# A change to a kernel

A Trainium2 kernel in raw Bass. Each change is traced through the code before it is run; then its result is given, and at the end why.

## The inputs

From the reference program:

~~~python
D_MODEL = 1024
BATCH = 1
SEQ = 256
DEPTH = 2
HEAD_DIM = 64
NSA_HEADS = 8
NSA_GROUPS = 2
CMP_BLOCK = 32
CMP_STRIDE = 16
CMP_HIDDEN = 256
SEL_BLOCK = 64
SEL_TOPK = 8
NSA_WINDOW = 512
SWA_HEADS = 8
SWA_GROUPS = 2
SWA_WINDOW = 128
FOX_HEADS = 8
FOX_GATE_BIAS = 3.0
Q_BLOCK = 128
REL_BUCKETS = 32
REL_MAX_DIST = 128
D_FF = 2816
N_BRANCH = 3
LN_EPS = 1e-5
DN_ALPHA = (2 * DEPTH) ** 0.25
DN_BETA = (8 * DEPTH) ** -0.25
W_A = NSA_HEADS * HEAD_DIM
KV_A = NSA_GROUPS * HEAD_DIM
W_B = SWA_HEADS * HEAD_DIM
KV_B = SWA_GROUPS * HEAD_DIM
W_C = FOX_HEADS * HEAD_DIM
D_IN = W_A + 6 * KV_A + 3 * NSA_HEADS + W_B + 2 * KV_B + 3 * W_C + FOX_HEADS
N_MIXERS = 2
SSD_D_INNER = 2 * D_MODEL
SSD_HEAD_DIM = 64
SSD_N_HEADS = SSD_D_INNER // SSD_HEAD_DIM
SSD_N_GROUPS = 4
SSD_HEADS_PER_GROUP = SSD_N_HEADS // SSD_N_GROUPS
SSD_D_STATE = 128
SSD_D_CONV = 4
SSD_CHUNK = 128
SSD_CONV_DIM = SSD_D_INNER + 2 * SSD_N_GROUPS * SSD_D_STATE
ATT_HEAD_DIM = 64
ROPE_THETA = 500000.0
def setup_inputs(seed=0):
    out = dict(first_inputs(seed))
    for name, value in second_inputs(seed + 1).items():
        if name != "x":
            out[name + "_2"] = value
    return out
def setup_inputs(seed=0):
    import zlib
    import numpy as np
    out = dict(_drawn_inputs(seed))
    spreads = {}
    factors = {'cmp_pe_k': 28.302,
     'cmp_pe_v': 5.167,
     'swa_sinks': 7.675,
     'fox_b_f': 39.64,
     'b_gate': 51.826,
     'ssd_conv_b_2': 3.151,
     'ssd_d_2': 30.103,
     'ssd_norm_w_2': 5.033,
     'moe_b_router_group_2': 18.366,
     'moe_b_router_expert_2': 6.492}
    for name, (base, spread) in spreads.items():
        noise = np.random.default_rng([zlib.crc32(name.encode()), seed]).standard_normal(out[name].shape)
        drawn = base * np.exp(spread * noise) if base else spread * noise
        out[name] = jnp.asarray(drawn.astype(out[name].dtype))
    for name, factor in factors.items():
        out[name] = (out[name] * factor).astype(out[name].dtype)
    return out
~~~

## The kernel

This version passes the check below. Parts that the changes do not touch are left out, as marked.

~~~python
from contextlib import ExitStack, contextmanager
import numpy as np
import concourse.bass as bass
from concourse import mybir
F32 = mybir.dt.float32
F32R = mybir.dt.float32r
I32 = mybir.dt.int32
ALU = mybir.AluOpType
ACT = mybir.ActivationFunctionType
AX = mybir.AxisListType.X
P = 128
D = 1024
S = 256
KT = D // P
TT = S // P
DEPTH = 2
HD = 64
# ... lines 18 to 20 left out
CHUNK = 256
EXPERTS = 32
HIDDEN = 512
ALPHA = (2 * DEPTH) ** 0.25
# ... lines 25 to 32 stand in the diff
UNITS = 3
UNIT = SLOT // 2
ARENA = 14192
# ... lines 36 to 41 left out
SLOTS = 64
class Signal:
    def __init__(self, sem, credit=0):
        self.sem = sem
# ... lines 46 to 50 left out
    def at(self, n):
        return self.base + n
class Chain:
    def __init__(self, sem):
        self.sem = sem
# ... lines 56 to 60 left out
class WeightStream:
    def __init__(self, ring, landed, used):
        self.ring = ring
        self.extra = None
        self.landed = landed
        self.used = used
        self.used_total = 0
        self.loads = []
        self.value = []
# ... lines 70 to 80 stand in the diff
        pos = len(self.loads)
        self.total[key] += 16 * len(loads)
        self.loads.append(loads)
        self.value.append(self.total[key])
        self.key.append(key)
        self.before.append(self.last[key] if key < RING else None)
        if key < RING and loads:
            self.last[key] = pos
        return pos
    def add(self, *loads):
        return self.enter(len(self.loads) % RING, loads)
    def direct(self, *loads):
        pos = self.add(*loads)
        self.freed(pos)
        return pos
    def freed(self, pos):
        self.used_total += 1
        self.release[pos] = (self.used, self.used_total)
    def align(self, place):
        while len(self.loads) % RING != place:
            self.add()
    def turns(self, source, n):
# ... lines 103 to 116 stand in the diff
    def issue(self, sp, upto):
        for pos in range(self.issued, min(upto, len(self.loads))):
            if self.before[pos] is not None and self.loads[pos]:
                sem, value = self.release[self.before[pos]]
                sp.wait_ge(sem, value)
            for into, src in self.loads[pos]:
                sp.dma_start(into(self.slot(pos)), src).then_inc(self.landed[self.key[pos]], 16)
        self.issued = max(self.issued, upto)
    def ready(self, eng, pos):
        eng.wait_ge(self.landed[self.key[pos]], self.value[pos])
class Units:
    def __init__(self, stream, upper, split, done):
        self.stream = stream
        self.upper_done = upper
        self.split = split
        self.done = done
# ... lines 133 to 135 left out
    def add(self, pos, cut, shape, last=False):
# ... lines 137 to 141 left out
    def part(self, n, which):
# ... lines 143 to 149 left out
    def upper(self, act, n):
        if n >= self.limit:
            return
        pos, cut, _ = self.all[n]
        self.stream.ready(act, pos)
        if n >= UNITS:
            act.wait_ge(self.done, n - UNITS + 1)
        act.activation(self.part(n, 0), cut(self.stream.slot(pos)), ACT.Copy).then_inc(self.upper_done, 1)
    def lower(self, dve, n):
        if n >= self.limit:
            return
        pos, cut, _ = self.all[n]
        dve.wait_ge(self.upper_done, n + 1)
        dve.tensor_tensor(self.part(n, 1), cut(self.stream.slot(pos)), self.part(n, 0).bitcast(F32), ALU.subtract).then_inc(self.split, 1)
def cols8(ap):
    return ap.rearrange("p (k n) -> p k n", k=8)
def rows4(ap):
    return ap.rearrange("p (k n) -> p k n", k=4)
def rows2(ap):
    return ap.rearrange("p (k n) -> p k n", k=2)
# ... lines 170 to 184 left out
def feature_products(c, pe, n, out, fresh=False):
# ... lines 186 to 188 left out
    for k in range(KT):
        if fresh and k % 4 == 0:
            pe.wait_ge(c.x_parts.sem, c.x_parts.at(k // 4 - 1))
# ... lines 192 to 209 left out
def parts_done(c, last):
    return [[(c.acc.sem, c.acc.at(1)), (c.acc.sem, c.acc.at(2))], [(c.acc.sem, c.acc.at(3)), (c.units.done, last + 1)]]
# ... lines 212 to 214 left out
    for half in halves:
# ... lines 216 to 223 left out
class DenseCounts:
    def __init__(self, c, l):
# ... lines 226 to 228 left out
        self.h_full = c.counted(f"dense_hidden_full_{l}").sem
# ... lines 230 to 233 left out
class PackedCounts:
    def __init__(self, c, l):
# ... lines 236 to 239 left out
        self.xe = sem("tokens_ready")
        self.hid_full = sem("hidden_products_full")
        self.sg_full = sem("silu_full")
        self.h_full = sem("hidden_full")
# ... lines 244 to 280 left out
        self.ps = c.counted("router_logits_in_psum")
# ... lines 282 to 301 left out
class Core:
    def __init__(self, nc, ctx, a, out):
# ... lines 304 to 306 left out
        self.counts = []
        self.ctx = ctx
        def sb(name, shape, dtype=F32):
# ... lines 310 to 315 stand in the diff
        self.ident = sb("ident", [P, P])
        self.ones = sb("ones", [P, P])
        self.zeros = sb("zeros", [P, 512])
# ... lines 319 to 321 left out
        self.normT = sb("norm_params_transposed", [P, NORMS * 2 * KT])
        self.norms_done = 0
        self.taken = 0
        self.etaken = 0
        self.ps = ctx.enter_context(nc.psum_tensor("ps", [P, 8, 512], F32))
        self.scratch = nc.dram_tensor("bias_scratch", [16, 512], F32, kind="Internal").ap()
        self.over = ctx.enter_context(nc.sbuf_tensor("slots_overrun", [1, 1], I32))
        self.lent = 0
# ... lines 330 to 338 left out
        self.h_full = self.counted("hidden_full")
        self.stat = self.counted("variance_ready")
        self.std = self.counted("std_ready")
# ... lines 342 to 347 left out
        self.x_parts = self.counted("xT_parts_ready")
# ... lines 349 to 362 left out
        self.dve_chain = Chain(ctx.enter_context(nc.semaphore("vector_chain")))
        self.act_chain = Chain(ctx.enter_context(nc.semaphore("scalar_chain")))
        self.dense = [DenseCounts(self, l) for l in range(DEPTH)]
        self.packed = [PackedCounts(self, l) for l in range(DEPTH)]
        self.heads = HeadCounts(self)
        self.proj = ProjCounts(self)
# ... lines 369 to 375 stand in the diff
                     ("weight_upper_parts_ready", "weight_parts_ready", "weight_unit_products_done")]
        self.units = Units(self.stream, *unit_sems)
        self.units_scope = None
        self.open_units()
        ctx.callback(self.close_units)
        self.open_arena()
        ctx.callback(self.close_arena)
    def open_units(self):
        self.units_scope = ExitStack()
        self.units.parts = self.units_scope.enter_context(self.nc.sbuf_tensor(f"weight_parts_{self.lent}", [P, UNITS, 2, UNIT], F32R))
    def close_units(self):
        self.units_scope.close()
    def open_arena(self, size=ARENA):
        self.arena_scope = ExitStack()
        self.arena = self.arena_scope.enter_context(self.nc.sbuf_tensor(f"arena_{self.lent}", [P, size], F32))
        self.arena_size = size
        self.taken = 0
# ... lines 393 to 399 left out
    def beside_arena(self, name, words):
        self.close_arena()
        with self.nc.sbuf_tensor(f"{name}_{self.lent}", [P, words], F32R) as rounded:
# ... lines 403 to 406 left out
    def over_arena(self, words):
        size = self.arena_size
        self.close_arena()
        with self.nc.sbuf_tensor(f"rounded_in_arena_{self.lent}", [P, words], F32R) as rounded:
# ... lines 411 to 413 left out
    def counted(self, name, credit=0):
        s = Signal(self.ctx.enter_context(self.nc.semaphore(name)), credit)
# ... lines 416 to 425 left out
    def take(self, n):
        v = self.arena[:, self.taken:self.taken + n]
        self.taken += n
        assert self.taken <= self.arena_size, self.taken
        return v
    def etake(self, n):
        v = self.E[:, self.etaken:self.etaken + n]
        self.etaken += n
        assert self.etaken <= 17 * 384
        return v
def window(view, offset, dims):
    return bass.AP(view.tensor, view.offset + offset, [view.ap[0]] + dims)
def setup_stage(c):
    nc, a, ps, block = c.nc, c.a, c.ps, c.block
    c.taken = 0
# ... lines 441 to 489 left out
    def _(dve):
        dve.memset(c.ones[:, :], 1.0)
        for at, weight in ((2, 1.0), (3, 0.5)):
# ... lines 493 to 499 left out
        ins.then_inc(c.x_parts.sem, 2)
# ... lines 501 to 516 left out
def flip_bias_stage(c):
# ... lines 518 to 521 left out
    def _(pe):
        pe.wait_ge(c.x_parts.sem, c.x_parts.at(0))
# ... lines 524 to 551 left out
def ffn_stage(c, plan, load_norm, load_first=None):
    ps, s, block = c.ps, c.stream, c.block
# ... lines 554 to 556 left out
    with ExitStack() as scope:
        def sb(name, shape, dtype=F32R):
            return scope.enter_context(c.nc.sbuf_tensor(f"{name}_{c.lent}", shape, dtype))
        h_parts = [sb(f"hidden_{part}", [P, 2, S]) for part in ("upper", "lower")]
        hid = [sb(f"hidden_{b}", [P, S], F32) for b in range(2)]
# ... lines 562 to 571 left out
        def _(pe):
            def hidden(n, half):
                m = 2 * n + half
                if m >= 4:
                    pe.wait_ge(c.h_full.sem, c.h_full.at(m - 3))
                for side in range(2):
                    feature_products(c, pe, U[6 * n + 2 * half + side], ps[:, 4 + m % 4, side * S:(side + 1) * S], fresh=(m == 0 and side == 0))
            def down(n, half, t, sides=(0, 1)):
                u = U[6 * n + 4 + half]
                w = c.units.both(u)
                if t == 0 and sides[0] == 0:
                    pe.wait_ge(c.units.split, u + 1)
                    pe.wait_ge(c.h_full.sem, c.h_full.at(2 * n + half + 1))
# ... lines 585 to 605 left out
        def _(act):
            for n in range(CHUNKS):
                for u in range(6):
                    if u in (1, 3):
                        m = 2 * n + u // 2
                        act.wait_ge(c.units.done, U[6 * n + u] + 1)
                        if m >= 2:
                            act.wait_ge(c.h_full.sem, c.h_full.at(m - 1))
# ... lines 614 to 621 left out
        def _(dve):
            for n in range(CHUNKS):
                for u in range(6):
                    if u in (1, 3):
# ... lines 626 to 629 left out
                        dve.tensor_tensor(hid[m % 2][:, :], up, sg[m % 2][:, :], ALU.mult).then_inc(c.h_hi.sem, c.h_hi.one())
                        dve.wait_ge(c.h_hi.sem, c.h_hi.at(m + 1))
                        dve.tensor_tensor(h_parts[1][:, j, :], hid[m % 2][:, :], h_parts[0][:, j, :].bitcast(F32),
                                          ALU.subtract).then_inc(c.h_full.sem, c.h_full.one())
                    if 6 * n + u < 6 * CHUNKS - 2:
                        c.units.lower(dve, U[6 * n + u] + UNITS)
    c.open_arena()
    done = parts_done(c, U[-1])
    c.next_stage()
    return done, [U[-2] + UNITS, U[-1] + UNITS]
def norm_loader(c, gamma, beta):
    def load(act):
        act.dma_start(c.norm[:, 0, :], gamma.partition_broadcast(P)).then_inc(c.norm_loaded.sem, 16)
        act.dma_start(c.norm[:, 1, :], beta.partition_broadcast(P)).then_inc(c.norm_loaded.sem, 16)
        c.norm_loaded.issued += 32
    return load
def norm_stage(c, weight, done, last=False, lead=(), upto=0):
    nc, ps, block = c.nc, c.ps, c.block
    scratch = c.tiny[:, 64:112]
    stats = scratch[:, 0:24].rearrange("p (t h n) -> p t h n", t=2, h=2)
    mv = scratch[:, 24:28].rearrange("p (t n) -> p t n", t=2)
    st = scratch[:, 28:36].rearrange("p (t n) -> p t n", t=2)
    gT = c.normT[:, c.norms_done * 2 * KT:(c.norms_done + 1) * 2 * KT]
    c.norms_done += 1
    xT = c.xT_raw
    eps = c.tiny[:, 2:3] if weight == 1.0 else c.tiny[:, 3:4]
# ... lines 656 to 669 left out
    def _(dve):
# ... lines 671 to 680 left out
        def scales(t):
            dve.wait_ge(c.stat.sem, c.stat.at(t + 1))
            dve.wait_ge(c.std.sem, c.std.at(t + 1))
# ... lines 684 to 686 left out
        def finished(t):
# ... lines 688 to 690 left out
            dve.wait_ge(c.std.sem, c.std.at(t + 1))
# ... lines 692 to 696 left out
        def raw(t):
            dve.wait_ge(c.xT_ps.sem, c.xT_ps.at(2 * t + 1))
            for k in range(4):
                dst, src = out_of_psum(t, k)
                ins = dve.tensor_scalar(dst, src, gT[:, k:k + 1], gT[:, KT + k:KT + k + 1], ALU.mult, ALU.add)
            ins.then_inc(c.xT_dve.sem, c.xT_dve.one())
        def lower(n):
# ... lines 704 to 708 left out
            if t == 1:
                ins.then_inc(c.x_parts.sem, c.x_parts.one())
# ... lines 711 to 735 left out
    def _(act):
        def deviation(t):
            act.wait_ge(c.stat.sem, c.stat.at(t + 1))
            act.activation(st[:, t, 1:2], mv[:, t, 1:2], ACT.Sqrt, bias=eps).then_inc(c.std.sem, c.std.one())
# ... lines 740 to 744 left out
        def raw(t):
            act.wait_ge(c.xT_ps.sem, c.xT_ps.at(2 * t + 2))
            for k in range(4, KT):
                dst, src = out_of_psum(t, k)
                ins = act.activation(dst, src, ACT.Identity, scale=gT[:, k:k + 1], bias=gT[:, KT + k:KT + k + 1])
# ... lines 750 to 752 left out
            sig = (c.xT_dve, c.xT_act)[h]
            act.wait_ge(sig.sem, sig.at(t + 1))
            act.activation(half(c.xTp[0], t, h), half(xT, t, h), ACT.Copy).then_inc(c.xT_hi.sem, c.xT_hi.one())
        deviation(0)
        if not last:
            normed(0)
            for n in lead[0:1]:
                c.units.upper(act, n)
        deviation(1)
        if not last:
            normed(1, (0,))
            raw(0)
# ... lines 765 to 769 left out
            for n in lead[1:]:
# ... lines 771 to 795 left out
        for which, op in ((0, ALU.mult), (1, ALU.add)):
# ... lines 797 to 802 left out
def keep_clock(c, pe, columns, bank=7):
# ... lines 804 to 806 left out
class MixPlan:
    def __init__(self, c, l):
        s, a = c.stream, c.a
        w = a["w_in"][l]
        def pair(c0, i):
            def part(g, h):
                lo, src = (2 * h + g) * HD, c0 + 256 * g + (2 * i + h) * HD
# ... lines 814 to 832 left out
        def head_pairs(w, r):
            def part(g):
# ... lines 835 to 841 left out
    c.taken = 0
# ... lines 843 to 882 left out
def mix_projection_stage(c, plan, b, l):
    nc, s, a, ps, block = c.nc, c.stream, c.a, c.ps, c.block
# ... lines 885 to 890 left out
    COMPRESS, DECAYS, TURN, CLOSE = 5, 6, 7, 9
    units = [plan.cmp, [plan.gf]] + plan.kv + plan.pairs + plan.kc + plan.vc
    s.release[plan.cw2] = (K.cmp_ps.sem, K.cmp_ps.at(3))
    def bank(g):
# ... lines 895 to 898 left out
    def _(sp):
        sp.wait_ge(c.x_parts.sem, c.x_parts.at(0))
        for dst, src in with_small:
            sp.dma_start(dst, src).then_inc(c.small.sem, 16)
# ... lines 903 to 907 left out
    def _(pe):
# ... lines 909 to 924 left out
        def decays():
            pe.wait_ge(K.log_f.sem, K.log_f.at(2))
            for t in range(TT):
                mm = pe.matmul(ps[0:72, 2, 0:S], b["lf"][:, t, :], c.tri[:, t, :], start=(t == 0), stop=(t == 1))
                if t == 0:
                    mm.then_inc(s.used, 4)
# ... lines 931 to 1081 left out
    def __init__(self, acc, k, values, bias, first=True, last=True, cmp=False, sink=None, fox=None, gate=None):
# ... lines 1083 to 1086 left out
        self.first = first
        self.last = last
# ... lines 1089 to 1105 left out
def heads_stage(c, plan, b, l, load_norm, rounded):
    nc, s, ps = c.nc, c.stream, c.ps
# ... lines 1108 to 1111 left out
    BR_BANKS = (7, 6, 4, 5)
    def part(tile, slot):
        at, n = SLOTS_AT[slot]
# ... lines 1115 to 1123 left out
    if True:
# ... lines 1125 to 1129 left out
        def _(pe):
# ... lines 1131 to 1225 left out
            for g in range(24):
                br, f = g // 8, g % 8
                bank = BR_BANKS[g % 4]
# ... lines 1229 to 1315 left out
        def _(dve):
# ... lines 1317 to 1327 left out
            def probs(n):
                p = pairs[n]
                least, total, rate = b["least"][n % 2], b["sums"][n % 2], b["rates"][n % 2]
# ... lines 1331 to 1429 left out
    done = parts_done(c, plan.out[-1])
# ... lines 1431 to 1434 left out
def token_mix(c, plan, l, load_norm):
    rounded = c.over_arena(20 * S)
# ... lines 1437 to 1487 left out
        self.std = proj.kept_dve
# ... lines 1489 to 1495 left out
def ssd_programs(c, plan, load_norm, rounded, over):
    nc, s, ps, a = c.nc, c.stream, c.ps, c.a
    K = c.ssd
    c.taken = 0
    c.etaken = 0
# ... lines 1501 to 1512 left out
    var, std, rstd, dtT = [c.take(S) for _ in range(4)]
# ... lines 1514 to 1526 left out
    y_parts = [over[:, at:at + 16 * S].rearrange("p (i n) -> p i n", i=16) for at in (16 * S, 0)]
    if True:
# ... lines 1529 to 1638 left out
        def _(act):
            ch = c.act_chain
            def conv_group(q):
                first = tile(4 * q)
                act.wait_ge(K.conv.sem, K.conv.at(4 * q + 4))
                act.activation(xbc[:, first:first + 4, :], xbc[:, first:first + 4, :], ACT.Silu).then_inc(K.conv_act.sem, K.conv_act.one())
            def deviation(g):
                act.wait_ge(K.var.sem, K.var.at(g + 1))
                act.activation(std, var, ACT.Sqrt).then_inc(K.std.sem, K.std.one())
# ... lines 1648 to 1653 left out
            def upper_rows(g):
                act.wait_ge(K.normed.sem, K.normed.at(g + 1))
                act.activation(y_parts[0][:, 4 * g:4 * g + 4, :], zT[:, 4 * g:4 * g + 4, :], ACT.Copy).then_inc(K.y_upper.sem, K.y_upper.one())
# ... lines 1657 to 1727 left out
        def _(dve):
# ... lines 1729 to 1749 left out
            def variance(g):
                dve.wait_ge(K.sq_ps.sem, K.sq_ps.at(g + 1))
                if g:
                    dve.wait_ge(K.std.sem, K.std.at(g))
                dve.tensor_scalar(var, ps[:, SQ_BANK, 0:S], 1.0 / 512, 1e-5, ALU.mult, ALU.add).then_inc(K.var.sem, K.var.one())
            def normed(g):
                dve.wait_ge(K.std.sem, K.std.at(g + 1))
# ... lines 1757 to 1762 left out
            def lower_rows(g):
                dve.wait_ge(K.y_upper.sem, K.y_upper.at(g + 1))
                v = zT[:, 4 * g:4 * g + 4, :]
                dve.tensor_tensor(y_parts[1][:, 4 * g:4 * g + 4, :], v, y_parts[0][:, 4 * g:4 * g + 4, :].bitcast(F32), ALU.subtract).then_inc(K.y_lower.sem, K.y_lower.one())
# ... lines 1767 to 1769 left out
            dve.wait_ge(c.x_parts.sem, c.x_parts.at(0))
# ... lines 1771 to 1848 left out
    done = parts_done(c, plan.out[-1])
# ... lines 1850 to 1852 left out
def every(v, first, step):
    return v[:, first:first + step * (P - 1) + 1:step]
class MoePlan:
    def __init__(self, c, l):
        s, a = c.stream, c.a
        s.align(RING - 1)
# ... lines 1859 to 1866 stand in the diff
        self.source = source
# ... lines 1868 to 1882 stand in the diff
    return done
def moe_programs(c, plan, l, load_norm, rounded):
# ... lines 1885 to 1891 stand in the diff
    at = [0]
    def rtake(n):
        v = rounded[:, at[0]:at[0] + n]
# ... lines 1895 to 1905 stand in the diff
    iota = c.router_small[:, 0:SLOTS + 1]
    first = c.router_small[:, SLOTS + 1:SLOTS + 37]
    bias = c.router_small[:, SLOTS + 37 + 36 * l:SLOTS + 73 + 36 * l]
# ... lines 1909 to 1912 left out
    start = c.taken
# ... lines 1914 to 1916 left out
    eg = c.take(8).rearrange("p (t n) -> p t n", t=2)
    e32 = c.take(64).rearrange("p (t n) -> p t n", t=2)
    o1 = c.take(64).rearrange("p (t n) -> p t n", t=2)
# ... lines 1920 to 1935 stand in the diff
    LOGITS, COUNTS, TURNED, MOST = 0, 1, 2, 3
    FIRST_BANKS, LATER_BANKS = ((4, 5), (0, 1)), ((4, 5), (4, 5))
    def over(v, t_step, n):
# ... lines 1939 to 1947 left out
        b = (FIRST_BANKS if m == 0 else LATER_BANKS)[half]
        return ps[:, b[0]:b[0] + 2, :]
    if True:
# ... lines 1951 to 1963 stand in the diff
            def gather(m, half):
                pe.wait_ge(K.chosen, m + 1)
                if m == 0:
                    pe.wait_ge(c.x_split.sem, c.x_split.at(2))
                else:
                    pe.wait_ge(K.xe, 2 * m + half)
                o = gathered_banks(m, half).rearrange("p b (k n) -> p (b k) n", k=2)
                for k in range(4):
                    f = (4 * half + k) * P
                    for t in range(TT):
                        for part in range(2):
                            mm = pe.matmul(o[:, k, :], x_parts[part][:, t, f:f + P], chosen[:, t, :],
# ... lines 1976 to 1978 left out
            pe.wait_ge(R.split.sem, R.split.at(1))
            for k in range(KT):
                if k % 4 == 0:
                    pe.wait_ge(c.x_parts.sem, c.x_parts.at(k // 4 - 1))
# ... lines 1983 to 1985 left out
            m.then_inc(R.ps.sem, R.ps.one())
            pe.wait_ge(R.kept.sem, R.kept.at(1))
# ... lines 1988 to 2004 left out
            pe.wait_ge(c.aux_dve.sem, c.aux_dve.at(6))
            for t in range(TT):
                pe.transpose(ps[0:64, TURNED, t * P:(t + 1) * P], slots[:, t, :, :].rearrange("p r n -> p (r n)"), c.ident[:, :])
# ... lines 2008 to 2017 stand in the diff
                        pe.wait_ge(K.xe, 2 * m + half + 1)
                        for w in range(2):
                            if half == 0 and i:
                                pe.wait_ge(K.y[w], i)
                            for k in range(4):
                                for e in range(2):
                                    q = 4 * half + 2 * w + e
# ... lines 2025 to 2031 stand in the diff
                def scatter(i):
                    pe.wait_ge(K.back, 2 * i + 2)
                    if i == 0:
                        pe.wait_ge(c.aux_dve.sem, c.aux_dve.at(8))
                        pe.wait_ge(K.xe, 2)
                    for half in range(2):
                        pe.wait_ge(K.y[half], i + 1)
                        for t in range(TT):
                            for part in range(2):
                                mm = pe.matmul(ps[:, 2 * t + half, :], back[:, t * P:(t + 1) * P], y_parts[part][:, half * 512:(half + 1) * 512],
                                               start=(i == 0 and part == 0), stop=(i == TURNS - 1 and part == 1))
                            if i == TURNS - 1:
# ... lines 2044 to 2046 left out
                def transpose_hidden(i):
                    pe.wait_ge(K.h_full, i + 1)
                    for j in range(4):
                        mm = pe.transpose(ps[:, 6, j * PAIR:(j + 1) * PAIR], every(h, j // 2 * CHUNK + j % 2, 2), c.ident[:, :])
                        if j == 0:
                            mm.then_inc(s.used, 1)
# ... lines 2053 to 2057 left out
                def down(i):
                    pe.wait_ge(K.hT_full, i + 1)
                    pe.wait_ge(K.back, 2 * i + 2)
                    for half in range(2):
                        for kk in range(4):
                            for e in range(2):
                                q = 8 + 2 * (kk // 2) + e
# ... lines 2065 to 2071 stand in the diff
                            mm.then_inc(K.y0_ps, 1)
                for i in range(TURNS):
                    hidden(i)
                    if i:
# ... lines 2076 to 2078 left out
                    if i < TURNS - 2:
                        gather(i // 2 + 1, i % 2)
                    down(i)
                scatter(TURNS - 1)
            def dense():
                pe.wait_ge(c.aux_dve.sem, c.aux_dve.at(8))
                pe.wait_ge(K.xe, 2)
                for t in range(TT):
                    for k in range(KT):
                        m = pe.transpose(ps[:, 4 + 2 * t + k // 4, k % 4 * P:(k % 4 + 1) * P], every(c.x[:, t, :], k // 4 * 512 + k % 4, 4), c.ident[:, :])
                m.then_inc(DN.xT_ps, 1)
# ... lines 2090 to 2115 stand in the diff
                                                  w[:, kk, half * 512:(half + 1) * 512], start=False, stop=False)
                                    if n == 0 and kk == 0 and t == 0 and half == 0:
# ... lines 2118 to 2123 stand in the diff
        @block.scalar
        def _(act):
            def tokens_out(m, half):
                act.wait_ge(K.gathered, 2 * m + half + 1)
                act.activation(xe[m % 2][:, 4 * half:4 * half + 4, :], gathered_banks(m, half).rearrange("p b (k n) -> p (b k) n", k=2), ACT.Copy
                               ).then_inc(K.xe, 1)
            s.ready(act, plan.router)
            act.activation(w_router[0], cols8(s.slot(plan.router))[:, :, 0:36], ACT.Copy).then_inc(R.hi.sem, R.hi.one())
            act.wait_ge(R.ps.sem, R.ps.at(1))
            act.activation(lgT[0:36, :], ps[0:36, LOGITS, 0:S], ACT.Copy).then_inc(R.kept.sem, R.kept.one())
# ... lines 2134 to 2144 left out
            def packed():
                for i in range(TURNS):
                    act.wait_ge(K.hid_full, i + 1)
                    if i:
                        act.wait_ge(K.h_full, i)
                    act.activation(sgp, ps[:, 6, :], ACT.Silu).then_inc(K.sg_full, 1)
                    act.wait_ge(K.hT_ps, i + 1)
                    act.activation(hT, ps[:, 6, :].rearrange("p (j n) -> p j n", j=4), ACT.Copy).then_inc(K.hT_full, 1)
                    if i < TURNS - 2:
                        tokens_out(i // 2 + 1, i % 2)
                    for half in range(2):
# ... lines 2156 to 2160 left out
                        else:
                            act.wait_ge(s.used, used0 + TURN * (i + 1))
                        act.activation(y_parts[0][:, half * 512:(half + 1) * 512], ps[:, 7 - half, :], ACT.Identity, scale=gate[:, 0:1]
                                       ).then_inc(K.y_hi[half], 1)
            def dense():
                act.wait_ge(c.aux_dve.sem, c.aux_dve.at(8))
                act.dma_start(c.gates_dram[l], gT[0:32, :]).then_inc(DN.gates_stored, 16)
                act.wait_ge(DN.gates_stored, 16)
                with act.Fori(0, TURNS) as i:
                    act.wait_ge(DN.up_gated, i * 2 * BODY + 2 * BODY)
                    act.dma_start(gates_turn.rearrange("p (e n) -> p e n", e=2), c.gates_dram[l, bass.ds(i * 2, 2), :].partition_broadcast(P)).then_inc(DN.gates_landed, 16)
                    for m in range(2 * BODY):
                        act.wait_ge(DN.hid_full, i * 2 * BODY + m + 1)
                        act.wait_ge(DN.h_full, i * 2 * BODY + m + 3)
                        act.activation(sg[m % 2], ps[:, 4 + m % 4, 0:S], ACT.Silu).then_inc(DN.sg_full, 1)
            branch(act, packed, dense)
        @block.vector
        def _(dve):
# ... lines 2179 to 2187 left out
            def lower_rows(t):
                dve.wait_ge(c.aux_act.sem, c.aux_act.at(t + 1))
                dve.tensor_tensor(x_parts[1][:, t, :].rearrange("p (h k n) -> p h k n", h=2, k=4),
                                  c.x[:, t, :].rearrange("p (h n k) -> p h k n", h=2, k=4),
                                  x_parts[0][:, t, :].bitcast(F32).rearrange("p (h k n) -> p h k n", h=2, k=4), ALU.subtract).then_inc(c.x_split.sem, c.x_split.one())
# ... lines 2193 to 2199 left out
            dve.wait_ge(c.x_parts.sem, c.x_parts.at(0))
            dve.wait_ge(R.hi.sem, R.hi.at(1))
            dve.tensor_tensor(w_router[1], cols8(s.slot(plan.router))[:, :, 0:36], w_router[0].bitcast(F32), ALU.subtract).then_inc(R.split.sem, R.split.one())
            dve.wait_ge(R.split.sem, R.split.at(1))
            dve.sem_inc(s.used, 1)
# ... lines 2205 to 2259 left out
            def packed():
                dve.wait_ge(c.aux_dve.sem, c.aux_dve.at(8))
                pick_turn(0)
                for i in range(TURNS):
# ... lines 2264 to 2269 left out
                    dve.tensor_tensor(h, ps[:, 7, :], sgp, ALU.mult).then_inc(K.h_full, 1)
# ... lines 2271 to 2275 left out
                    dve.tensor_tensor_reduce(junk, back.bitcast(F32), ps[:, 7, S:2 * S], 1.0, 0.0, ALU.mult, ALU.add, gate[:, 0:1]).then_inc(K.back, 1)
# ... lines 2277 to 2283 left out
            def dense():
                dve.wait_ge(K.xe, 2)
                dve.memset(sg[0], 0.0).then_inc(DN.h_full, 4)
                dve.memset(upg[0], 0.0).then_inc(DN.up_gated, 2 * BODY)
                dve.wait_ge(DN.xT_ps, 1)
                for t in range(TT):
                    m = dve.tensor_copy(xT[:, :, t * P:(t + 1) * P], ps[:, 4 + 2 * t:6 + 2 * t, :].rearrange("p b (k n) -> p (b k) n", k=4))
                m.then_inc(DN.xT_full, 1)
                with dve.Fori(0, TURNS) as i:
                    dve.wait_ge(DN.gates_landed, i * 16 + 16)
                    for n in range(BODY):
                        for j in range(2):
                            m = 2 * n + j
                            dve.wait_ge(s.used, i * TURN + used0)
                            dve.wait_ge(DN.sg_full, i * 2 * BODY + m + 1)
                            dve.tensor_tensor(upg[m % 2], ps[:, 4 + m % 4, S:2 * S], gates_turn[:, n // 2 * S:(n // 2 + 1) * S],
                                              ALU.mult).then_inc(DN.up_gated, 1)
                            dve.wait_ge(DN.up_gated, i * 2 * BODY + 2 * BODY + m + 1)
                            dve.tensor_tensor(hid[n][:, j, :], upg[m % 2], sg[m % 2], ALU.mult).then_inc(DN.h_full, 1)
            branch(dve, packed, dense)
    done = [[(c.acc.sem, c.acc.at(2 * h + t + 1)) for h in range(2)] for t in range(TT)]
# ... lines 2305 to 2339 left out
def dilated_mixer(c, plan, load_norm):
    nc, s, ps, a = c.nc, c.stream, c.ps, c.a
    K = c.dilated
    c.taken = 0
    c.etaken = 0
# ... lines 2345 to 2368 left out
    def bank(p):
# ... lines 2370 to 2378 left out
    def logits_of(i, h, slot, g=None):
        at, n = ((0, S), (3 * S, P))[slot]
# ... lines 2381 to 2389 left out
    if True:
# ... lines 2391 to 2398 left out
        def _(pe):
# ... lines 2400 to 2480 left out
            out_rows(1, 1).then_inc(s.used, 1)
# ... lines 2482 to 2488 left out
        def _(act):
# ... lines 2490 to 2507 left out
            for p, units in enumerate(plan.units):
                kind, g, m = plan.order[p]
                for j, n in enumerate(units):
                    c.units.upper(act, n + UNITS)
                    if j == 1:
                        act.wait_ge(c.units.done, n + 1)
                        if kind == "v":
                            dst, src = v[:, g, :, m * CHUNK:(m + 1) * CHUNK], bank(p).rearrange("p (t n) -> p t n", t=2)
                        else:
                            if raws >= 2:
                                act.wait_ge(K.turned.sem, K.turned.at(raws - 1))
                            dst, src = raw[raws % 2], bank(p)
                            raws += 1
                        act.activation(dst, src, ACT.Copy).then_inc(K.pieces.sem, K.pieces.one())
# ... lines 2522 to 2532 left out
        def _(dve):
            ch = c.dve_chain
            def angles():
                dve.wait_ge(c.small.sem, c.small.at(48))
                dve.wait_ge(c.x_parts.sem, c.x_parts.at(0))
# ... lines 2538 to 2548 left out
            def turn(r):
                if r == 0:
                    dve.wait_ge(K.trig_act.sem, K.trig_act.at(1))
                else:
                    dve.wait_ge(K.turned.sem, K.turned.at(r))
                out = tiles(turn_of[r])
                dve.wait_ge(K.pieces.sem, K.pieces.at(turn_of[r] + 1))
                dve.tensor_tensor(out, halves(raw[r % 2]), twice(cosT), ALU.mult)
                dve.wait_ge(K.rot_ps.sem, K.rot_ps.at(r + 1))
                ch.link(dve, dve.tensor_tensor(halves(tmp), halves(ps[:, ROT_BANK, :]), twice(sinT), ALU.mult))
                dve.tensor_tensor(out, out, halves(tmp), ALU.add).then_inc(K.turned.sem, K.turned.one())
# ... lines 2560 to 2614 left out
    done = [[(c.acc.sem, c.acc.at(2 * t + h + 1)) for h in range(2)] for t in range(TT)]
    c.next_stage()
    return done
def build(nc, a, out):
    with ExitStack() as ctx:
# ... lines 2620 to 2630 left out
        for l, (ffn1, mix, ffn2) in enumerate(plans):
            done, lead = ffn_stage(c, ffn1, norm_loader(c, a["ln1_g"][l], a["ln1_b"][l]), load_bias_tiles if l == 0 else None)
            norm_stage(c, 0.5, done, lead=lead)
            if l == 0:
                flip_bias_stage(c)
            done, lead = token_mix(c, mix, l, norm_loader(c, a["ln2_g"][l], a["ln2_b"][l]))
            norm_stage(c, 1.0, done, lead=lead)
            done, lead = ffn_stage(c, ffn2, norm_loader(c, a["ln3_g"][l], a["ln3_b"][l]))
            norm_stage(c, 0.5, done, lead=lead)
        done = ssd_mixer(c, ssd, norm_loader(c, a["ln_g_2"][0, 0], a["ln_b_2"][0, 0]))
        norm_stage(c, 1.0, done)
        done = moe_stage(c, moe0, 0, norm_loader(c, a["ln_g_2"][0, 1], a["ln_b_2"][0, 1]))
        first = c.units.limit
        c.units.limit = len(c.units.all)
        norm_stage(c, 1.0, done, lead=[first, first + 1, first + 2])
        done = dilated_mixer(c, dil, norm_loader(c, a["ln_g_2"][1, 0], a["ln_b_2"][1, 0]))
        norm_stage(c, 1.0, done)
        done = moe_stage(c, moe1, 1, norm_loader(c, a["ln_g_2"][1, 1], a["ln_b_2"][1, 1]))
        norm_stage(c, 1.0, done, last=True)
        return c
def t5_bucket(dist):
# ... lines 2652 to 2655 left out
def constants():
# ... lines 2657 to 2683 left out
    first = np.concatenate([8 - np.arange(4), 64 - np.arange(32)]).astype(f)
# ... lines 2685 to 2717 left out
~~~

## The check

Each version is built for the chip and then run in the instruction-level simulator with its race detector on. The run must end, and the outputs must be finite and agree with the reference within bounds. A version can fail by a data race, a semaphore race, a deadlock, NaN or inf, wrong values, a read of memory that it has not written, or a refusal by the build. The simulator fills memory that was never written with NaN and refuses most reads of bytes that still belong to an earlier tile.

## Change 1, to the kernel above

~~~diff
--- before.py
+++ after.py
@@ -25,8 +25,10 @@
 LN_EPS = 1e-5
 NC_CMP = 15
 RING = 8
-EXTRA = 4
-TURN = RING + EXTRA
+EXTRA = 8
+TURN = 12
+PLACES = RING + EXTRA
+GROUP = 4
 SLOT = 2048
 AHEAD = RING - 2
 BODY = 4
@@ -70,11 +72,11 @@
         self.before = []
         self.key = []
         self.last = [None] * RING
-        self.total = [0] * (RING + EXTRA)
+        self.total = [0] * PLACES
         self.release = {}
         self.issued = 0
     def piece(self, key):
-        return self.ring[:, key, :] if key < RING else self.extra[:, key - RING, :]
+        return self.ring[:, key, :] if key < RING else self.extra[key - RING]
     def slot(self, pos):
         return self.piece(self.key[pos])
     def enter(self, key, loads):
@@ -103,14 +105,15 @@
         p0 = len(self.loads)
         assert p0 % RING == 0
         used0 = self.used_total
-        for i in range(n):
-            for q in range(TURN):
-                pos = self.enter(q, (source(q, 0),) if i == 0 else ())
-                if i:
-                    self.total[q] += 16
+        for m in range(n * TURN):
+            if m < PLACES:
+                self.enter(m, (source(m % TURN, m // TURN),))
+            else:
+                self.enter(m % PLACES, ())
+                self.total[m % PLACES] += 16
         self.used_total += n * TURN
         for q in range(RING):
-            pos = p0 + (n - 1) * TURN + q
+            pos = p0 + n * TURN - PLACES + q
             self.last[q] = pos
             self.release[pos] = (self.used, used0 + pos - p0 + 1)
         return p0, used0
@@ -310,6 +313,8 @@
             return ctx.enter_context(nc.sbuf_tensor(name, shape, dtype))
         self.ring = sb("ring", [P, RING, SLOT])
         self.x = sb("x_rows", [P, TT, D])
+        with nc.sbuf_tensor("slots_over_xT", [P, 2, SLOT], F32) as over_xT:
+            self.over_xT = over_xT
         self.xTp = [sb(f"xT_{part}", [P, KT, S], F32R) for part in ("upper", "lower")]
         self.norm = sb("norm_params", [P, 2, D])
         self.E = sb("bias_tiles", [P, 17 * 384])
@@ -369,7 +374,7 @@
         self.ssd = SsdCounts(self.heads, self.proj)
         self.dilated = DilatedCounts(self.heads, self.proj)
         self.router = RouterCounts(self)
-        landed = [ctx.enter_context(nc.semaphore(f"weights_landed_{n}")) for n in range(RING + EXTRA)]
+        landed = [ctx.enter_context(nc.semaphore(f"weights_landed_{n}")) for n in range(PLACES)]
         used = ctx.enter_context(nc.semaphore("weights_used"))
         self.stream = WeightStream(self.ring, landed, used)
         unit_sems = [ctx.enter_context(nc.semaphore(name)) for name in
@@ -1859,8 +1864,8 @@
         self.router = s.direct(((lambda v: cols8(v)[:, :, 0:4]), a["moe_w_router_group_2"][l].rearrange("(k p) n -> p k n", p=P)),
                                ((lambda v: cols8(v)[:, :, 4:36]), a["moe_w_router_expert_2"][l].rearrange("(k p) n -> p k n", p=P)))
         wg, wu, wd = a["moe_w_gate_2"][l], a["moe_w_up_2"][l], a["moe_w_down_2"][l]
-        def source(q, i):
-            e, half = i * 2 + q % 2, (q // 4 if q < 8 else (q - 8) // 2)
+        def source(q, i, g=None):
+            e, half = (g * (2 * GROUP) if g is not None else 0) + (i * 2 + q % 2), (q // 4 if q < 8 else (q - 8) // 2)
             if q < 8:
                 return rows4, (wu, wg)[q % 4 // 2][bass.ds(e, 1), half * 4 * P:(half + 1) * 4 * P, :].rearrange("o (p k) n -> p (o k) n", p=P)
             return rows2, wd[bass.ds(e, 1), half * CHUNK:(half + 1) * CHUNK, :].rearrange("o (p k) n -> p (o k) n", p=P)
@@ -1868,15 +1873,17 @@
         self.pos, self.used0 = s.turns(source, EXPERTS // 2)
         self.end = len(s.loads)
 PAIR = 2 * SLOTS
-MOE_ROUNDED = 6 * D + 4 * PAIR + 3 * S + P + 2 * KT * 36
+MOE_ROUNDED = 6 * D + 4 * PAIR + 3 * S + P
+MOE_PLACES = 5
 def moe_stage(c, plan, l, load_norm):
     c.close_arena()
     c.close_units()
     with ExitStack() as scope:
         rounded = scope.enter_context(c.nc.sbuf_tensor(f"moe_rounded_{l}", [P, MOE_ROUNDED], F32R))
-        c.stream.extra = scope.enter_context(c.nc.sbuf_tensor(f"moe_slots_{l}", [P, EXTRA, SLOT], F32))
-        c.open_arena(ARENA + UNITS * 2 * UNIT - MOE_ROUNDED - EXTRA * SLOT)
-        done = moe_programs(c, plan, l, load_norm, rounded)
+        c.open_arena(ARENA + UNITS * 2 * UNIT - MOE_ROUNDED - MOE_PLACES * SLOT)
+        with c.nc.sbuf_tensor(f"moe_slots_{l}", [P, MOE_PLACES, SLOT], F32) as places:
+            c.stream.extra = [places[:, n, :] for n in range(MOE_PLACES)] + [c.E[:, 0:SLOT]] + [c.over_xT[:, n, :] for n in range(2)]
+            done = moe_programs(c, plan, l, load_norm, rounded)
         c.close_arena()
     c.open_units()
     c.open_arena()
@@ -1885,7 +1892,7 @@
     nc, s, ps, a = c.nc, c.stream, c.ps, c.a
     K, DN, R = c.packed[l], c.dense[l], c.router
     p0, used0 = plan.pos, plan.used0
-    landed0 = [s.value[p0 + q] for q in range(TURN)]
+    landed0 = [s.value[p0 + q] for q in range(PLACES)]
     TURNS = EXPERTS // 2
     over_max = 1
     rows_pending = c.rows_pending
@@ -1895,11 +1902,11 @@
         at[0] += n
         assert at[0] <= MOE_ROUNDED
         return v
-    w_router = [rtake(KT * 36).rearrange("p (k n) -> p k n", k=KT) for _ in range(2)]
     x_parts = [rtake(2 * D).rearrange("p (t n) -> p t n", t=2) for _ in range(2)]
     chosen = rtake(4 * PAIR).rearrange("p (t n) -> p t n", t=2)
     back = rtake(S)
     y_parts = [rtake(D) for _ in range(2)]
+    w_router = [part[:, 0:KT * 36].rearrange("p (k n) -> p k n", k=KT) for part in y_parts]
     turnT = rtake(2 * S)
     pick = rtake(P)
     c.taken = 0
@@ -1920,16 +1927,18 @@
     o2 = c.take(64).rearrange("p (t n) -> p t n", t=2)
     w32 = c.take(128).rearrange("p (t r n) -> p t r n", t=2, r=2)
     sc = c.take(32).rearrange("p (k t) -> p k t", t=2)
-    c.etaken = 0
-    xe = [take(KT * 2 * PAIR).rearrange("p (k n) -> p k n", k=KT) for take in (c.take, c.etake)]
+    c.taken = start
+    h = c.take(HIDDEN)
+    sgp = c.take(HIDDEN)
+    junk = c.take(S)
+    hT = c.take(4 * PAIR).rearrange("p (j n) -> p j n", j=4)
+    c.etaken = SLOT
+    xe = [c.etake(KT * 2 * PAIR).rearrange("p (k n) -> p k n", k=KT) for _ in range(2)]
     xT = xe[1]
     lgT = c.etake(S)
-    h = c.etake(HIDDEN)
-    sgp = c.etake(HIDDEN)
-    junk = c.etake(S)
-    hT = c.etake(4 * PAIR).rearrange("p (j n) -> p j n", j=4)
+    c.etaken = SLOT
+    hid = [c.etake(2 * S).rearrange("p (k n) -> p k n", k=2) for _ in range(BODY)]
     c.taken = start
-    hid = [c.take(2 * S).rearrange("p (k n) -> p k n", k=2) for _ in range(BODY)]
     sg = [c.take(S) for _ in range(2)]
     upg = [c.take(S) for _ in range(2)]
     gates_turn = c.take(2 * S)
@@ -1951,13 +1960,20 @@
         block = c.block
         @block.sync
         def _(sp):
-            sp.wait_ge(c.x_parts.sem, c.x_parts.at(0))
-            s.issue(sp, p0 + TURN)
-            with sp.Fori(1, TURNS) as i:
-                for q in range(TURN):
-                    sp.wait_ge(s.used, i * TURN + (used0 + q - TURN + 1))
-                    into, src = plan.source(q, i)
-                    sp.dma_start(into(s.piece(q)), src).then_inc(s.landed[q], 16)
+            def refill(n, g=None):
+                at = used0 + n - PLACES + 1
+                sp.wait_ge(s.used, at if g is None else g * (GROUP * TURN) + at)
+                into, src = plan.source(n % TURN, n // TURN, g)
+                sp.dma_start(into(s.piece(n % PLACES)), src).then_inc(s.landed[n % PLACES], 16)
+            sp.wait_ge(c.std.sem, c.std.at(0))
+            s.issue(sp, p0 + PLACES - 2)
+            sp.wait_ge(R.ps.sem, R.ps.at(1))
+            s.issue(sp, p0 + PLACES)
+            for n in range(PLACES, GROUP * TURN):
+                refill(n)
+            with sp.Fori(1, TURNS // GROUP) as g:
+                for n in range(GROUP * TURN):
+                    refill(n, g)
             s.issue(sp, plan.end + AHEAD)
         @block.tensor
         def _(pe):
@@ -2008,10 +2024,11 @@
                 m = pe.transpose(ps[0:64, TURNED, S + t * P:S + (t + 1) * P], w32[:, t, :, :].rearrange("p r n -> p (r n)"), c.ident[:, :])
             m.then_inc(c.aux_pe.sem, c.aux_pe.one())
             def packed():
-                def piece(q):
-                    return s.piece(q)
+                def piece(q, i):
+                    return s.piece((i * TURN + q) % PLACES)
                 def landed(q, i):
-                    pe.wait_ge(s.landed[q], i * 16 + landed0[q])
+                    n = i * TURN + q
+                    pe.wait_ge(s.landed[n % PLACES], n // PLACES * 16 + landed0[n % PLACES])
                 def hidden(i):
                     m, e0 = i // 2, i % 2 * PAIR
                     for half in range(2):
@@ -2025,7 +2042,7 @@
                                     if k == 0:
                                         landed(q, i)
                                     mm = pe.matmul(ps[e * SLOTS:(e + 1) * SLOTS, 7 - w, :], xe[m % 2][:, 4 * half + k, e0 + e * SLOTS:e0 + (e + 1) * SLOTS],
-                                                   rows4(piece(q))[:, k, :], start=(half == 0 and k == 0), stop=(half == 1 and k == 3))
+                                                   rows4(piece(q, i))[:, k, :], start=(half == 0 and k == 0), stop=(half == 1 and k == 3))
                                     if k == 3 and q < 7:
                                         mm.then_inc(s.used, 1)
                     mm.then_inc(K.hid_full, 1)
@@ -2065,7 +2082,7 @@
                                 if half == 0 and kk % 2 == 0:
                                     landed(q, i)
                                 mm = pe.matmul(ps[e * SLOTS:(e + 1) * SLOTS, 7 - half, :], hT[:, kk, e * SLOTS:(e + 1) * SLOTS],
-                                               rows2(piece(q))[:, kk % 2, half * 512:(half + 1) * 512], start=(kk == 0), stop=(kk == 3))
+                                               rows2(piece(q, i))[:, kk % 2, half * 512:(half + 1) * 512], start=(kk == 0), stop=(kk == 3))
                                 if half == 1 and kk % 2 == 1:
                                     mm.then_inc(s.used, 1)
                         if half == 0:
@@ -2090,26 +2107,31 @@
                 for b in range(4):
                     pe.matmul(ps[:, b, :], c.zeros[0:1, 0:P], c.zeros[0:1, :], start=True, stop=False)
                 pe.wait_ge(DN.xT_full, 1)
-                with pe.Fori(0, TURNS) as i:
+                def turn(g, r):
+                    def at(q):
+                        return (r * TURN + q) % PLACES
+                    def arrived(q):
+                        k = at(q)
+                        pe.wait_ge(s.landed[k], g * (16 * GROUP * TURN // PLACES) + ((r * TURN + q) // PLACES * 16 + landed0[k]))
                     for n in range(BODY):
                         for j in range(2):
                             m_ = 2 * n + j
                             bank = 4 + m_ % 4
-                            pe.wait_ge(DN.h_full, i * 2 * BODY + m_ + 1)
+                            pe.wait_ge(DN.h_full, g * (GROUP * 2 * BODY) + (r * 2 * BODY + m_ + 1))
                             for q in range(2):
                                 for k in range(KT):
                                     slot = 4 * (k // 4) + 2 * (1 - q) + n // 2
                                     if n % 2 == 0 and j == 0 and k % 4 == 0:
-                                        pe.wait_ge(s.landed[slot], i * 16 + landed0[slot])
-                                    m = pe.matmul(ps[:, bank, q * S:(q + 1) * S], every(rows4(s.piece(slot))[:, k % 4, :], n % 2 * CHUNK + j, 2),
+                                        arrived(slot)
+                                    m = pe.matmul(ps[:, bank, q * S:(q + 1) * S], every(rows4(s.piece(at(slot)))[:, k % 4, :], n % 2 * CHUNK + j, 2),
                                                   xT[:, k, :], start=(k == 0), stop=(k == KT - 1))
                             m.then_inc(DN.hid_full, 1)
                     for n in range(BODY):
                         slot = 8 + 2 * (n % 2) + n // 2
-                        pe.wait_ge(s.landed[slot], i * 16 + landed0[slot])
-                        w = rows2(s.piece(slot))
+                        arrived(slot)
+                        w = rows2(s.piece(at(slot)))
                         for kk in range(2):
-                            pe.wait_ge(DN.h_full, i * 2 * BODY + 4 + 2 * n + kk + 1)
+                            pe.wait_ge(DN.h_full, g * (GROUP * 2 * BODY) + (r * 2 * BODY + 4 + 2 * n + kk + 1))
                             for t in range(TT):
                                 for half in range(2):
                                     m = pe.matmul(ps[:, 2 * t + half, :], hid[n][:, kk, t * P:(t + 1) * P],
@@ -2118,6 +2140,9 @@
                                         m.then_inc(s.used, 8)
                         if n != 1:
                             m.then_inc(s.used, 2 if n == 2 else 1)
+                with pe.Fori(0, TURNS // GROUP) as g:
+                    for r in range(GROUP):
+                        turn(g, r)
                 for b in (0, 2, 1, 3):
                     pe.matmul(ps[:, b, 0:1], c.zeros[0:1, 0:P], c.zeros[0:1, 0:1], start=False, stop=True).then_inc(c.acc.sem, 1)
             branch(pe, packed, dense)
~~~

### Trace

1. The diff, hunk by hunk.
- Constants: EXTRA 8, TURN stays 12, PLACES 16, GROUP 4.
- `piece` indexes a list of views, and `total` has 16 entries.
- `turns` rotates 192 pieces through 16 places.
- `over_xT` [P, 2, 2048] is allocated and closed just before `xTp`.
- There are 16 landed semaphores.
- `source` takes a group g.
- MOE_ROUNDED loses 576 words, and the stage allocates five places; the sixth lies in E, the last two in `over_xT`.
- `w_router` moves into `y_parts`.
- `xe` moves to E; `h`, `sgp`, `junk` and `hT` move to the arena at `start`; `hid` moves to E.
- SP waits on `c.std`, then on `R.ps`, and refills by place.
- The packed and dense PE code index places and landed counts; the dense PE loop runs in groups of four turns.

2. Place arithmetic. There are n*TURN = 16*12 = 192 pieces, and 192/16 = 12 rounds. Piece 0 has place 0, piece 16 has place 0, piece 100 has place 4, piece 191 has place 15. Does the closing loop still name ring places correctly? `pos = p0 + n * TURN - PLACES + q` gives 176+q, and (176+q)%16 = q. Its release value is used0+177+q, the count after piece 176+q is consumed. 192%8 = 0, so later `add` calls keep their keys. The counts agree.

3. Landed totals. For m<16, `enter` adds 16 to the total and records it. Each later entry records first and then adds 16, so a place ends 12*16 higher. PE in packed waits `n // PLACES * 16 + landed0`: piece 15 waits landed0[15], piece 16 waits landed0[0]+16, piece 191 waits landed0[15]+176. In dense, g adds 16*4*12/16 = 48, and r, q add (r*12+q)//16*16. For g=3, r=3, q=11 that is 144+32 = 176. The two branches match.

4. Could two DMAs into one place be in flight on one landed semaphore? Refill n waits `used0 + n - PLACES + 1`. For n=16 it is used0+1, for n=47 it is used0+32, and for g=1, n=0 it is 48+used0-15 = used0+33. Piece n-16 is counted used only after PE waited for its landing. No overlap exists, which is what the Trainium skill's DMA page asks: one semaphore per in-flight slot.

5. Does `used` follow piece order? In packed, q = 4*half+2*w+e is counted in ascending order, with q=7 counted by the transpose; down counts 8, 9 and then 10, 11. Dense adds 8 at the first down product, 1 after slot 8, nothing at n=1 (slot 10), 2 after slot 9, 1 after slot 11. The count never overstates what PE has finished, since the skill's tensor page says matmuls complete in program order.

6. `source` with g: e = 8g + 2i + q%2. For g=1, n=0 it is expert 8; for g=3, n=47 it is 24+6+1 = 31. Half selection uses q alone. In range.

7. `over_xT` is 2*2048 words, and `xTp` is two tensors of 8*256 = 2048 words, so places 14 and 15 lie over the split xT. Who still reads `xTp`? The router's logits products. SP issues only to `p0 + PLACES - 2`, then `sp.wait_ge(R.ps.sem, R.ps.at(1))`, and `m.then_inc(R.ps.sem, ...)` follows the logits loop. The gathers read `x_parts`, and dense transposes `c.x`. After the stage, the norm's writes to `xTp` follow `done`, whose acc increments follow PE's last piece. Closed at both ends.

8. SP now waits `c.std.at(0)` instead of `x_parts.at(0)`. Can a DMA into places 8..13 hit arena or E bytes still in use by the norm? `s.issue` goes in order. Position p0+7 has key 7, whose previous load is the router slot (`s.align(RING - 1)`, then `direct`). Its release needs used0, reached by `dve.sem_inc(s.used, 1)`, which stands after DVE's `wait_ge(c.x_parts.sem, c.x_parts.at(0))` and the router split. So keys 8..13 are still issued after the norm's parts. Keys 0..6 are ring slots guarded by `release`. The early start reaches only the ring.

9. Deadlock through that order? The router load was entered before p0, and its split needs x_parts and that load; neither needs keys 7 to 15. R.ps needs only the split and `xTp`. Pieces 14 and 15 belong to turn 1, so turn 0 does not depend on them. Progress holds.

10. Space. The MoE block: rounded 6144+512+768+128 = 7552; places 10240; arena 14192+6144-7552-10240 = 2544 words. The three sum to 20336, the same total as the passing stage. The temporary `over_xT` is handed back to `xTp`, so the peak does not grow.

11. Arena fit. The old arena was 20336-8128-8192 = 4016 and held start + hid 2048 + sg 512 + upg 512 + gates_turn 512, so start ≤ 432. The new packed set is 512+512+256+512 = 1792, ending by 2224, under 2544. The new dense set is 1536. Router scratch fitted beside the old 2048-word xe[0], so it ends by 4016-2048 = 1968. Fits.

12. Overlay of `h` on router scratch, with `sgp`, `junk`, `hT` after it. The first `sgp` write waits hid_full, which comes after PE's w32 transposes and the gather; `h` waits on it in turn. DVE's packed code begins with `aux_dve.at(8)`. The old dense code already overlaid everything past `start`, with `gT` kept for its DMA. Whether later `chosen` values read something past `start` stands on lines left out; the bound of 432 leaves room for `slots` (128) and `gT` (256) before `start`. No printed line shows a conflict.

13. E: 17*384 = 6528 words. Place 13 takes 0..2047, xe[0] 2048..4095, xe[1] 4096..6143, lgT 6144..6399. `hid` covers 2048..4095, over xe[0] only; dense DVE waits `K.xe, 2`, so ACT's token writes are over, and dense PE reads xe[1] alone. Mixer data in E is finished by step 8 for place 13, and the xe writes come later than the router.

14. `w_router` in `y_parts`: 288 of 1024 words each, both F32R. Writers are ACT, then DVE, which also reads `w_router[0]`; PE reads both, up to R.ps. ACT writes `y_parts[0]` only after a waited product, and `y_parts[1]` follows y_hi. Ordered.

15. Dense groups: `DN.h_full` waits g*32 + r*8 + m_+1, the old i*8 + m_+1 with i = 4g+r. The ACT and DVE loops still run 16 times with matching totals, 128 increments each.

16. Weighing. The riskiest access is the DMA into places 14 and 15 over `xTp`, closed by the R.ps wait before the second `issue`; the early std wait is closed by the router's slot at p0+7. What is left is the scratch overlay behind unprinted lines. No fault follows from the printed code, so a pass is forecast.

Verdict before the run: it passes the check (chance of passing: 83 in 100).

### Result

The version failed with a data race.

~~~text
RaceCondition: Single-core race (core 0)
WRITE(weight_parts_11) without proper synchronization with prior op READ(moe_rounded_0) which is PE instruction #11669, but this WRITE is only synchronized with PE instructions through #11667.
Prior Instruction I-20017 :  PE Matmult out=[dt.float32@ps_set+1536:[[4096, 128], [1, 512]]] in=[dt.float32r@moe_rounded_0_set+6400:[[7552, 128], [1, 512]], dt.float32r@moe_rounded_0_set+4736:[[7552, 128], [1, 128]]] start_tensor_calc=False stop_tensor_calc=True tile_size=(128, 128) tile_position=(0, 0)  update:S[first_tokens_accumulated]++1
Current Instruction I-21699 : ACT Activation wait:S[weight_unit_products_done]>=441 out=[dt.float32r@weight_parts_11_set+4096:[[6144, 128], [1, 1024]]] in=[dt.float32@ring_set:[[16384, 128], [256, 8], [1, 128]], 0, 1, 0] func=ActivationFunctionType.Copy  update:S[weight_upper_parts_ready]++1
~~~

## Trying a fix

PE's final `scatter` matmul reads `back` at +4736 and increments `first_tokens_accumulated`; ACT's `upper` write covers words 4096 to 5119 of `weight_parts_11`, waiting for 441, so unit 443. #11667 ends half 1, t 0; #11669 ends t 1. `lead[0]` follows `normed(0)`, likely ordered only by `done[0]`, while #11669 belongs to `done[1]`. The sizes imply that both tensors start at one address. Dropping the leading `w_router` blocks moved `back` from 5184..5439 to 4608..4863, inside the write; the old order kept it above. A repair must fill 4096..5119 with data finished before that count. Moving `turnT` and `pick` ahead of `back` does so without delaying ACT; `y_parts` also leaves the window.

~~~diff
--- before.py
+++ after.py
@@ -1905,9 +1905,9 @@
     x_parts = [rtake(2 * D).rearrange("p (t n) -> p t n", t=2) for _ in range(2)]
     chosen = rtake(4 * PAIR).rearrange("p (t n) -> p t n", t=2)
+    turnT = rtake(2 * S)
+    pick = rtake(P)
     back = rtake(S)
     y_parts = [rtake(D) for _ in range(2)]
     w_router = [part[:, 0:KT * 36].rearrange("p (k n) -> p k n", k=KT) for part in y_parts]
-    turnT = rtake(2 * S)
-    pick = rtake(P)
     c.taken = 0
     iota = c.router_small[:, 0:SLOTS + 1]
~~~

`chosen` fills 4096..4607 and `turnT` 4608..5119; `back` starts at 5248, and the total stays 7552. The last `turnT` use likely precedes the final `K.back`, hence the scatter. The lower part, 5120..6143, still meets `back` and `y_parts[0]`, as in the passing layout. `w_router[1]` now lies at 6528..6815, over the former arena, but its DVE write follows the norm. The second MoE stage and its new overlays remain unproven, so a hidden fault is possible. Chance of passing: 83 in 100.

The patched version passed the check.

The run confirms that the new order removes the reported race; it was not run on a chip. The patch cures the fault and gives up nothing of the change. "A repair must fill 4096..5119" is too strong: ACT waiting for the fourth accumulation count would also do. That `turnT` is finished earlier was guessed at left-out lines. The cure lies in the layout and not in a wait: the `lead[0:1]` call still precedes `deviation(1)`, but the upper parts of all three unit places now end below `back`, which starts at 5248. That the lower part, which still meets `back` and `y_parts[0]`, is written late enough rests on left-out lines and on the passing run.

## Why change 1 failed

The rule: bytes handed to a new tenant may be overwritten only after the last read of what lies there, and a partial completion count orders only the reads it covers. It comes from the message and from the Trainium skill's overview: engines are independent without a semaphore. Before the change, the early write met only data that earlier products had finished reading.

A chip has no order here either, so `back` could be overwritten; whether timing ever allows it is not run.

The trace in hindsight. The false step is 16; steps 10 and 14 stop short. Step 10 added the sizes ("The three sum to 20336") but not the new offsets inside `moe_rounded`. Step 14 closed with "Ordered" after looking only at accesses up to the stage's own end. No step visited the next tenant of those bytes, although `c.open_units()` follows in `moe_stage` and `build` passes `lead=[first, first + 1, first + 2]` to the norm after `moe0`.

Adding up the `rtake` calls and setting them beside the three units' parts would have shown the danger: `upper` waits only for the landed load and `c.units.done`, and the lead call precedes `deviation(1)`, while `done` has a separate entry per row tile. The unit number modulo 3 rests on lines left out; the message supplies it.

Step 16's "No fault follows from the printed code" falls with this. The place arithmetic, landed totals and group waits of steps 2, 3 and 15 hold.

To carry over. When a change drops or moves a piece inside a borrowed buffer, recompute the offset of every later piece and check the next tenant's first writes against the last reads of whatever now lies there. A tenant that starts after a partial completion count needs either a further wait or an explicit drain that covers the last read of the bytes it writes, or bytes whose last read that partial count already covers.
